# A change to a kernel

A Trainium2 kernel in Tile. Each change is traced through the code before it is run; then its result is given, and at the end why.

## The inputs

From the reference program:

~~~python
D_MODEL = 1024
BATCH = 1
SEQ = 512
DEPTH = 2
CHUNK = 64
N_META = 16
Q_BLOCK = 128
PAD = Q_BLOCK - N_META
N_A_LAYERS = DEPTH // 2
N_B_LAYERS = DEPTH - N_A_LAYERS
RMS_EPS = 1e-6
GN_EPS = 1e-5
ROPE_THETA = 10000.0
MASK_VALUE = -1e30
RET_HEADS = 4
RET_QK_DIM = D_MODEL // RET_HEADS
RET_V_DIM = 2 * D_MODEL // RET_HEADS
RET_IN = 2 * RET_HEADS * RET_QK_DIM + 2 * RET_HEADS * RET_V_DIM
MLA_HEADS = 8
MLA_NOPE = 128
MLA_ROPE = 64
MLA_V = 128
MLA_Q_RANK = 768
MLA_KV_RANK = 512
FFN_HIDDEN = ((8 * D_MODEL + 3 * 256 - 1) // (3 * 256)) * 256
kernel_name = "yoco_retention_mla_meta_chunk_causal_trunk"
_drawn_inputs = setup_inputs
def setup_inputs(seed: int = 0) -> dict:
    key = jax.random.key(seed)
    ks = jax.random.split(key, 24)
    f32 = jnp.float32
    res = (2 * DEPTH) ** -0.5
    def w(k, shape, fan_in, scale=1.0):
        return jax.random.normal(k, shape, f32) * (fan_in ** -0.5) * scale
    def gain(k, shape):
        return 1.0 + 0.02 * jax.random.normal(k, shape, f32)
    return {
        "x": jax.random.normal(ks[0], (BATCH, SEQ, D_MODEL), f32),
        "meta": jax.random.normal(ks[1], (N_META, D_MODEL), f32),
        "norm_mix_g": gain(ks[2], (DEPTH, D_MODEL)),
        "norm_ffn_g": gain(ks[3], (DEPTH, D_MODEL)),
        "ret_w_in": w(ks[4], (N_A_LAYERS, D_MODEL, RET_IN), D_MODEL),
        "ret_gn_g": gain(ks[5], (N_A_LAYERS, RET_HEADS * RET_V_DIM)),
        "ret_w_o": w(ks[6], (N_A_LAYERS, RET_HEADS * RET_V_DIM, D_MODEL), RET_HEADS * RET_V_DIM, res),
        "mla_norm_kv_g": gain(ks[7], (D_MODEL,)),
        "mla_w_kv_a": w(ks[8], (D_MODEL, MLA_KV_RANK + MLA_ROPE), D_MODEL),
        "mla_kv_a_norm_g": gain(ks[9], (MLA_KV_RANK,)),
        "mla_w_kv_b": w(ks[10], (MLA_KV_RANK, MLA_HEADS * (MLA_NOPE + MLA_V)), MLA_KV_RANK),
        "mla_w_q_a": w(ks[11], (N_B_LAYERS, D_MODEL, MLA_Q_RANK), D_MODEL),
        "mla_q_a_norm_g": gain(ks[12], (N_B_LAYERS, MLA_Q_RANK)),
        "mla_w_q_b": w(ks[13], (N_B_LAYERS, MLA_Q_RANK, MLA_HEADS * (MLA_NOPE + MLA_ROPE)), MLA_Q_RANK),
        "mla_w_o": w(ks[14], (N_B_LAYERS, MLA_HEADS * MLA_V, D_MODEL), MLA_HEADS * MLA_V, res),
        "ffn_w1": w(ks[15], (DEPTH, D_MODEL, FFN_HIDDEN), D_MODEL),
        "ffn_w3": w(ks[16], (DEPTH, D_MODEL, FFN_HIDDEN), D_MODEL),
        "ffn_w2": w(ks[17], (DEPTH, FFN_HIDDEN, D_MODEL), FFN_HIDDEN, res),
        "final_g": gain(ks[18], (D_MODEL,)),
    }
def setup_inputs(seed=0):
    import zlib
    import numpy as np
    out = dict(_drawn_inputs(seed))
    spreads = {}
    factors = {'norm_mix_g': 4.311,
     'norm_ffn_g': 5.255,
     'ret_gn_g': 8.0,
     'mla_norm_kv_g': 8.0,
     'mla_kv_a_norm_g': 8.0,
     'mla_q_a_norm_g': 8.0,
     'final_g': 2.907}
    for name, (base, spread) in spreads.items():
        noise = np.random.default_rng([zlib.crc32(name.encode()), seed]).standard_normal(out[name].shape)
        drawn = base * np.exp(spread * noise) if base else spread * noise
        out[name] = __import__('jax').numpy.asarray(drawn.astype(out[name].dtype))
    for name, factor in factors.items():
        out[name] = (out[name] * factor).astype(out[name].dtype)
    return out
~~~

## The kernel

This version passes the check below. Parts that the changes do not touch are left out, as marked.

~~~python
from contextlib import ExitStack
from functools import partial
import numpy as np
import concourse.bacc as bacc
import concourse.bass as bass
import concourse.tile as tile
from concourse import mybir
from concourse.bass_utils import run_bass_kernel_spmd
F32 = mybir.dt.float32
F32R = mybir.dt.float32r
BF16 = mybir.dt.bfloat16
AF = mybir.ActivationFunctionType
ALU = mybir.AluOpType
AX = mybir.AxisListType
PSUM = bass.MemoryType.PSUM
P = 128
D = 1024
KD = D // P
SEQ = 512
META = 16
T = SEQ + META
HT = T // 2
CHUNK = 64
RH = 4
RDV = 512
MH = 8
NOPE = 128
ROPE = 64
QRANK = 768
KVRANK = 512
HID = 2816
KH = HID // P
XOFF = 144
TW = XOFF + SEQ
RMS_EPS = 1e-6
GN_EPS = 1e-5
MASK = -1e30
WC = 1024
WP = 512
EW = 4 * HT
RET_SLOTS = 45
MLA_SLOTS = 53
PARTS = (3, 3, 3, 2)
Q1, Q2, Q3, Q4, Q5, Q6, Q7 = 0, 1, 2, 6, 5, 4, 3
GAINS = {"mix0": (0, 8), "ffn0": (8, 8), "kv": (16, 8), "mix1": (24, 8), "ffn1": (32, 8),
         "final": (40, 8), "kva": (48, 4), "qa": (52, 6), "gn": (58, 16)}
NG = 74
FILL = ((0, 0, 2, 1, 2), (2, 0, 2, 0, 1), (1, 0, 2, 2, 1), (1, 0, 1, 1, 2),
        (0, 1, 1, 1, 2), (1, 1, 1, 1, 2), (0, 1, 2, 2, 2), (0, 1, 0, 2, 2))
def drain(steps):
    for _ in steps:
        pass
class Pieces:
    def __init__(self, tiles):
        self.tiles = tiles
    def __getitem__(self, key):
        rows, c = key
        i = c.start // WP
        return self.tiles[i][rows, c.start - i * WP : c.stop - i * WP]
class Filler:
    def __init__(self, work):
        self.work = work
    def step(self):
        while self.work:
            first = next(iter(self.work))
            try:
                return next(self.work[first])
            except StopIteration:
                del self.work[first]
    def steps(self, n):
        for _ in range(n):
            self.step()
    def until(self, name):
        while name in self.work:
            first = next(iter(self.work))
            drain(self.work.pop(first))
class Head:
    def __init__(self, k, n, kn, v, vi, qn, qr, krh, krl):
        self.k, self.nc = k, k.nc
        self.kn, self.v, self.vi, self.qn, self.qr, self.krh, self.krl = kn, v, vi, qn, qr, krh, krl
        self.p = [None] * 4
        self.pm = k.meta_p[n % 2]
    def scores(self, i):
        nc = self.nc
        scale = (NOPE + ROPE) ** -0.5
# ... lines 86 to 88 left out
        ps = self.k.ps()
        spans = [(0, max(nk, 256))] if nk <= 512 else [(0, HT), (HT, HT)]
        for b, (c0, w) in enumerate(spans):
# ... lines 92 to 101 left out
        one = len(spans) == 1
# ... lines 103 to 105 left out
        mx = self.k.small.tile([P, 4], F32, tag="mx", name=self.k.name("mx"))
# ... lines 107 to 109 left out
        nc.vector.reciprocal(out=mx[:, 3:4], in_=mx[:, 2:3])
        nc.vector.tensor_scalar(out=p[:, :nk], in0=p[:, :nk], scalar1=mx[:, 3:4], scalar2=None, op0=ALU.mult)
    def weights(self, i):
        k, nc, p = self.k, self.nc, self.p[i]
        qs = slice(i * P, (i + 1) * P)
        if i == 0:
            self.ph, self.pl = ([k.wide(F32R)[:, : 2 * SEQ].rearrange("p (j q) -> p j q", j=2) for _ in range(2)]
                                for _ in range(2))
            for z in (self.ph, self.pl):
                nc.vector.memset(z[1].bitcast(F32)[:, 1, 256:384], 0.0)
        pt = k.ps()
        for j in range(i + 1):
            nc.tensor.transpose(pt[:, j * P : (j + 1) * P], p[:, META + j * P : META + (j + 1) * P], k.ident)
        nc.tensor.transpose(pt[:META, 512 : 512 + P], p[:, :META], k.ident)
        ptv = pt[:, : (i + 1) * P].rearrange("p (j q) -> p j q", q=P)
        for j in range(0, i + 1, 2):
            js = slice(0, min(2, i + 1 - j))
            k.split(self.ph[j // 2][:, js, qs], self.pl[j // 2][:, js, qs], ptv[:, j : min(j + 2, i + 1)])
        k.stacked(self.pm[:, qs], pt[:META, 512 : 512 + P], 64)
# ... lines 129 to 139 left out
        hi, lo = k.slot(F32R), k.slot(F32R)
        k.split(hi[:, :SEQ], lo[:, :SEQ], po[:, :SEQ])
        return hi, lo
class Kernel:
    def __init__(self, ctx, tc, a):
        self.tc, self.nc, self.a = tc, tc.nc, a
        nc = self.nc
        self.cp = ctx.enter_context(tc.tile_pool(name="const", bufs=1))
        self.small = ctx.enter_context(tc.tile_pool(name="small", bufs=6))
        self.tp = ctx.enter_context(tc.tile_pool(name="temps", bufs=4))
        self.open = {}
        self.n = 0
    def name(self, s):
        self.n += 1
        return f"{s}_{self.n}"
    def pool(self, name, side="left", bufs=1, space=None):
        kw = {"space": space} if space else {}
        self.n += 1
        c = self.tc.tile_pool(name=f"{name}{self.n}", bufs=bufs, side=side, reuse_waits="tile", **kw)
        self.open[name] = c
        return c.__enter__()
    def shut(self, *names):
        for n in names:
            self.open.pop(n).__exit__(None, None, None)
    def slot(self, dtype=F32, pool=None):
        return (pool or self.sp).tile([P, T], dtype, tag="slot", name=self.name("s"))
    def temp(self):
        return self.tp.tile([P, T], F32, tag="tmp", name=self.name("t"))
    def wide(self, dtype=F32):
        return self.tp.tile([P, EW], dtype, tag="wide", name=self.name("e"))
    def bank(self):
        return self.pp.tile([P, 512], F32, tag="bk", name=self.name("bk"))
    def ps(self):
        return self.pp.tile([P, 1024], F32, tag="ps", name=self.name("ps"))
    def const(self, shape, dtype=F32, name=None, src=None, eng=None):
        t = self.cp.tile(shape, dtype, tag=name, name=name)
        if src is not None:
            (eng or self.nc.gpsimd).dma_start(out=t, in_=src)
        return t
    @staticmethod
    def halves(ps):
        return ps.rearrange("p (h c) -> p h c", h=2)[:, :, :HT]
    @staticmethod
    def two(x):
        return x.rearrange("p (h c) -> p h c", h=2)
    def view(self, ps, full):
        return self.halves(ps) if full else ps[:, :SEQ]
    def cols(self, x, full):
        return self.two(x[:, :T]) if full else x[:, :SEQ]
    def tt(self, out, a, b, op):
        self.nc.vector.tensor_tensor(out=out, in0=a, in1=b, op=op)
    def split(self, hi, lo, src):
        self.nc.scalar.copy(out=hi, in_=src)
        self.tt(lo, src, hi.bitcast(F32), ALU.subtract)
    def stacked(self, dst, src, lo_at):
        hi_at = 96 - lo_at
        self.nc.scalar.copy(out=dst[:META], in_=src)
        self.tt(dst[lo_at : lo_at + META], src, dst[:META].bitcast(F32), ALU.subtract)
        self.nc.scalar.copy(out=dst[hi_at : hi_at + META], in_=src)
    def split_scaled(self, hi, lo, src, scale):
        self.nc.scalar.activation(out=hi, in_=src, func=AF.Copy, scale=scale)
        self.nc.vector.scalar_tensor_tensor(
            out=lo, in0=src, scalar=scale, in1=hi.bitcast(F32), op0=ALU.mult, op1=ALU.subtract)
    def weight_tiles(self, n=WC):
        hi, lo = zip(*(self.ring() for _ in range(-(-n // WP))))
        return self.raw(), Pieces(hi), Pieces(lo)
    def raw(self):
        return self.wp.tile([P, self.wide_raw], F32, tag="raw", name=self.name("raw"))
    def weight_pool(self, wide_raw, raws, rings):
        self.wide_raw, self.rings = wide_raw, rings
        self.wp = self.pool("wp", bufs=raws)
    def ring(self):
        return tuple(self.wp.tile([P, WP], F32R, tag=t, name=self.name(t), bufs=self.rings) for t in ("whi", "wlo"))
    def weights(self, src, n=WC):
        raw, hi, lo = self.weight_tiles(n)
        self.nc.sync.dma_start(out=raw[:, :n], in_=src)
        for c0 in range(0, n, WP):
            c = slice(c0, min(n, c0 + WP))
            self.split(hi[:, c], lo[:, c], raw[:, c])
        return hi, lo
    def mm(self, ps, w, x, first, last, full):
        mm = self.nc.tensor.matmul
        for i, (p, q) in enumerate(((0, 0), (0, 1), (1, 0))):
            s, e = first and i == 0, last and i == 2
            if full:
                for h in range(2):
                    mm(ps[:, h * 512 : h * 512 + HT], w[p], x[q][:, h * HT : (h + 1) * HT], start=s, stop=e)
            else:
                mm(ps[:, :SEQ], w[p], x[q], start=s, stop=e)
    def gemm(self, src, m0, nm, x, full, chunk_k=8, evac=None, mid=None, mid_at=0):
        nk = len(x)
        for m in range(m0, m0 + nm):
            ps = self.ps()
            for k0 in range(0, nk, chunk_k):
                k1 = min(nk, k0 + chunk_k)
                hi, lo = self.weights(src[m][:, k0 * P : k1 * P], (k1 - k0) * P)
                for k in range(k0, k1):
                    c = slice((k - k0) * P, (k - k0 + 1) * P)
                    self.mm(ps, (hi[:, c], lo[:, c]), self.pair(x[k], full), k == 0, k == nk - 1, full)
            if mid and m == m0 + mid_at:
                mid()
            evac(m, ps)
            yield
    def pair(self, x, full):
        n = T if full else SEQ
        return x[0][:, :n], x[1][:, :n]
    def square_add(self, acc, x, first):
        if first:
            self.nc.scalar.activation(out=acc, in_=x, func=AF.Square)
        else:
            t = self.temp()
            tv = t[:, : acc.shape[-1]]
            self.nc.scalar.activation(out=tv, in_=x, func=AF.Square)
            self.tt(acc, acc, tv, ALU.add)
    def parted(self, acc, full):
        n = T if full else SEQ
        hi, lo = self.slot(F32R), self.slot(F32R)
        self.split(hi[:, :n], lo[:, :n], acc[:, :n])
        return hi, lo
    def colsum(self, acc, full):
        ps = self.ps()
        n, w = (T, HT) if full else (SEQ, SEQ)
        one, acc = (self.ones_r, acc) if isinstance(acc, tuple) else (self.ones, (acc,))
        for i, z in enumerate(acc):
            for h in range(n // w):
                self.nc.tensor.matmul(ps[:, h * 512 : h * 512 + w], one, z[:, h * w : (h + 1) * w],
                                      start=i == 0, stop=i == len(acc) - 1)
        return ps
    def rstd(self, r, acc, n, eps, full):
        self.root(r, self.colsum(acc, full), n, eps, full)
    def root(self, r, ps, n, eps, full):
        rv = self.cols(r, full)
        self.nc.scalar.activation(out=rv, in_=self.view(ps, full), func=AF.Sqrt, scale=1.0 / n, bias=eps)
        w = T if full else SEQ
        self.nc.vector.reciprocal(out=r[:, :w], in_=r[:, :w])
    def g(self, name, i):
        o = GAINS[name][0] + i
        return self.gains[:, o : o + 1]
    def run(self):
        nc, a = self.nc, self.a
        self.h = [self.const([P, T], name=f"h{k}") for k in range(KD)]
        self.gains = self.const([P, P], name="gains", src=a["gains"], eng=nc.sync)
        self.ones = self.const([P, P], name="ones")
        nc.vector.memset(self.ones, 1.0)
        self.ones_r = self.const([P, P], F32R, name="ones_r")
        nc.vector.memset(self.ones_r.bitcast(F32), 1.0)
        self.eps_rms = self.const([P, 1], name="eps_rms")
        nc.vector.memset(self.eps_rms, RMS_EPS)
        self.eps_gn = self.const([P, 1], name="eps_gn")
        nc.vector.memset(self.eps_gn, GN_EPS)
        self.acc = self.const([P, T], name="acc")
        self.r = self.const([P, T], name="r")
        self.yp = self.pool("yp", "right", 8)
        self.weight_pool(3 * WP, 2, 5)
        self.metas("rm", KD)
        self.pp = self.pool("pp", bufs=4, space=PSUM)
        self.sp = self.pool("sp", bufs=RET_SLOTS)
        self.retention()
        self.shut("pp", "yp")
        self.hp = self.pool("hp", "right", 4)
        self.ffn(0, True)
        self.shut("hp", "wp")
        self.weight_pool(2 * WP, 3, 6)
        self.metas("mm", 4)
        self.pp = self.pool("pp", bufs=4, space=PSUM)
        self.sp = self.pool("sp", bufs=MLA_SLOTS)
        self.mla()
        self.shut("pp", "sp", "mm", "wp")
        self.weight_pool(3 * WP, 2, 5)
        self.xp = self.pool("xp", bufs=4)
        self.hp = self.pool("hp", "right", 4)
        for k in range(KD):
            self.prep_ffn(1, k)
        self.ffn(1, False)
        self.shut("hp", "wp")
    def metas(self, name, n):
        pool = self.pool(name)
        make = lambda t, shape: pool.tile(shape, F32R, tag=t, name=self.name(t))
        self.meta_v = [make(f"meta_v{i}", [80, RDV]) for i in range(2)]
        self.meta_p = [make(f"meta_p{i}", [80, T]) for i in range(2)]
        self.xm = make("xm", [P, n, 48])
        for z in self.meta_v + self.meta_p + [self.xm]:
            self.nc.vector.memset(z.bitcast(F32), 0.0)
    def prep(self, k, name, acc, full):
        v = self.h[k] if full else self.h[k][:, META:]
        n = T if full else SEQ
        hi, lo = self.slot(F32R), self.slot(F32R)
        self.split_scaled(hi[:, :n], lo[:, :n], v, self.g(name, k))
        if acc is not None:
            self.square_add(acc[:, :n], v, k == 0)
        return hi, lo
    def prep_ffn(self, layer, k):
        full = layer == 0
        n = T if full else SEQ
        v = self.h[k] if full else self.h[k][:, META:]
        if k == 0:
            self.x = []
        if k % 2 == 0:
            self.vv = self.wide()[:, : 2 * n].rearrange("p (i c) -> p i c", i=2)
        self.nc.scalar.activation(out=self.vv[:, k % 2], in_=v, func=AF.Copy, scale=self.g(f"ffn{layer}", k))
        self.square_add(self.acc[:, :n], v, k == 0)
        if k % 2:
            self.x.append(self.operands(self.xp, self.vv, n // 2))
    def prep_mla(self, k):
        if k == 0:
            self.x, self.xq = [], []
        self.x.append(self.prep(k, "kv", self.acc, True))
        self.xq.append(self.prep(k, "mix1", None, False))
    def retention(self):
        nc, a = self.nc, self.a
        src = (a["w_k"][0], a["w_k"][1], a["w_q"][0])
        w = []
        for i in range(2):
            raw, hi, lo = self.weight_tiles()
            w.append([[t[:, h * 512 : (h + 1) * 512] for t in (raw, hi, lo)] for h in range(2)])
        w.append([[self.slot()[:, :512], self.slot(F32R)[:, :512], self.slot(F32R)[:, :512]] for h in range(2)])
        (nc.gpsimd).dma_start(out=self.h[0], in_=a["xT"][:, 0])
        for z, y in zip(w, src):
            nc.sync.dma_start(out=z[0][0][:, 0:512], in_=y[:, 0:512])
        (nc.gpsimd).dma_start(out=self.h[1], in_=a["xT"][:, 1])
        (nc.gpsimd).dma_start(out=self.h[2], in_=a["xT"][:, 2])
        (nc.gpsimd).dma_start(out=self.h[3], in_=a["xT"][:, 3])
        for z, y in zip(w, src):
            nc.sync.dma_start(out=z[1][0][:, 0:512], in_=y[:, 512:1024])
        (nc.gpsimd).dma_start(out=self.h[4], in_=a["xT"][:, 4])
        (nc.gpsimd).dma_start(out=self.h[5], in_=a["xT"][:, 5])
        (nc.gpsimd).dma_start(out=self.h[6], in_=a["xT"][:, 6])
        (nc.gpsimd).dma_start(out=self.h[7], in_=a["xT"][:, 7])
        pk, pq = [self.ps(), self.ps()], [self.ps()]
        x = []
        acc = self.slot()
        for k in range(KD):
            c = slice(k % 4 * P, (k % 4 + 1) * P)
            x.append(self.prep(k, "mix0", None, True))
            for ps, z in zip(pk + pq, w):
                raw, hi, lo = z[k // 4]
                self.split(hi[:, c], lo[:, c], raw[:, c])
                self.mm(ps, (hi[:, c], lo[:, c]), x[k], k == 0, k == KD - 1, True)
            self.square_add(acc, self.h[k], k == 0)
        ct, st = self.slot(), self.slot()
        nc.gpsimd.dma_start(out=ct, in_=a["trig"][:, 0])
        nc.gpsimd.dma_start(out=st, in_=a["trig"][:, 1])
        drain(self.gemm(a["w_q"], 1, 1, x, True, evac=lambda m, ps: pq.append(ps)))
        k, q = self.rotate(pk, ct, st), self.rotate(pq, ct, st)
        values = self.ret_values(0, x)
        next(values)
        self.meta_tiles(x)
        r = self.slot()
        ps = self.colsum(acc, True)
# ... lines 389 to 394 left out
        for lo, hi, n in ((0, 4, P), (4, 5, META)):
            nc.vector.tensor_scalar(out=rc[:n, lo:hi], in0=pc[:n, lo:hi], scalar1=1.0 / D, scalar2=RMS_EPS,
                                    op0=ALU.mult, op1=ALU.add)
        nc.vector.reciprocal(out=rc, in_=rc)
# ... lines 399 to 426 left out
            def silu_gate(m, ps):
                t = self.temp()
                self.tt(self.two(t), self.halves(ps), self.two(r), ALU.mult)
                s = self.slot()
                nc.scalar.activation(out=s, in_=t, func=AF.Silu)
                gate.append(s)
# ... lines 433 to 439 left out
        self.xp = self.pool("xp", bufs=4)
        drain(project)
    def rotate(self, got, c, s):
        p1, p2 = (self.halves(p) for p in got)
        out = []
        for u, w, op in ((c, s, ALU.subtract), (s, c, ALU.add)):
            m1, m2 = self.slot(), self.temp()
            self.tt(self.two(m1), p1, self.two(u), ALU.mult)
            self.tt(self.two(m2), p2, self.two(w), ALU.mult)
            self.tt(m1, m1, m2, op)
            out.append(m1)
        return out
    def meta_tiles(self, x):
        for k, z in enumerate(x):
            for i in range(2):
                self.nc.scalar.copy(out=self.xm[:, k, 32 * i : 32 * i + META], in_=z[i].bitcast(F32)[:, :META])
    def token_rows(self, x, xm, w, j, out):
        mm = self.nc.tensor.matmul
        ps = self.ps()
        last = len(x) - 1
# ... lines 460 to 473 left out
        self.nc.scalar.copy(out=t, in_=ps[32:48, :256])
# ... lines 475 to 527 left out
        mm = self.nc.tensor.matmul
# ... lines 529 to 547 left out
    def group_norm(self, hd, o, gate, y):
# ... lines 549 to 562 left out
        late = hd < RH - 1
# ... lines 564 to 568 left out
        for vt in range(4):
            while len(gate) <= vt:
                yield
            nc.vector.scalar_tensor_tensor(out=o[vt], in0=o[vt], scalar=self.g("gn", 4 * hd + vt), in1=rs,
                                           op0=ALU.mult, op1=ALU.mult)
            self.tt(o[vt], o[vt], gate[vt], ALU.mult)
            pool = self.yp if hd == RH - 1 else None
            hi, lo = self.slot(F32R, pool), self.slot(F32R, pool)
            self.split(hi, lo, o[vt])
            y.append((hi, lo))
    def ret_project(self, hd, y):
        for mp in range(KD // 2):
            hi, lo = self.weights(self.a["w_ro"][hd, mp])
            for i in range(2):
                m = 2 * mp + i
                ps = self.ps()
                for k in range(4):
                    c = slice((i * 4 + k) * P, (i * 4 + k + 1) * P)
                    self.mm(ps, (hi[:, c], lo[:, c]), y[k], k == 0, k == 3, True)
                hv = self.two(self.h[m])
                self.tt(hv, self.halves(ps), hv, ALU.add)
                if hd == RH - 1:
                    self.prep_ffn(0, m)
                yield
    def operands(self, pool, vv, w):
        nc = self.nc
        add = nc.gpsimd.tensor_tensor
        xp = pool.tile([P, 7, 2, HT], F32R, tag="xp", name=self.name("xp"))
        tm = self.wide()[:, : 4 * w].rearrange("p (j c) -> p j c", j=4)
        (b11, b12), (b21, b22) = ((vv[:, i, :w], vv[:, i, w : 2 * w]) for i in range(2))
        add(out=tm[:, 2], in0=b12, in1=b11, op=ALU.subtract)
        add(out=tm[:, 0], in0=b12, in1=b22, op=ALU.subtract)
        add(out=tm[:, 1], in0=b22, in1=tm[:, 2], op=ALU.subtract)
        add(out=tm[:, 3], in0=b21, in1=tm[:, 1], op=ALU.subtract)
        self.split(xp[:, 0:2, 0, :w], xp[:, 0:2, 1, :w], vv[:, :, :w])
        self.split(xp[:, 3:7, 0, :w], xp[:, 3:7, 1, :w], tm)
        self.split_scaled(xp[:, 2, 0, :w], xp[:, 2, 1, :w], b22, -1.0)
        return xp
    def factors(self, src, n):
        nc = self.nc
        raw = self.raw()
        s1, s2, s3 = (self.wp.tile([P, WP], F32, tag=t, name=self.name(t), bufs=1)[:, :n] for t in ("s1", "s2", "s3"))
        nc.sync.dma_start(out=s3, in_=src[:, 3 * n : 4 * n])
        nc.sync.dma_start(out=raw[:, : 3 * n], in_=src[:, : 3 * n])
        a11, a12, a22 = (raw[:, i * n : (i + 1) * n] for i in range(3))
        nc.gpsimd.tensor_tensor(out=s1, in0=s3, in1=a22, op=ALU.add)
        nc.gpsimd.tensor_tensor(out=s3, in0=s3, in1=a11, op=ALU.add)
        for j, z in enumerate((a11, s3, s2, s1, a12, a22, s2)):
            if j == 2:
                nc.gpsimd.tensor_tensor(out=s2, in0=s1, in1=a11, op=ALU.add)
            if j == 6:
                nc.gpsimd.tensor_tensor(out=s2, in0=s2, in1=a12, op=ALU.add)
            hi, lo = (t[:, :n] for t in self.ring())
            self.split(hi, lo, z)
            yield hi, lo
    def quad(self, src, xs, w):
        nc = self.nc
        n = len(xs) * P
        fac = self.factors(src, n)
        ev = self.wide()[:, : 4 * w].rearrange("p (j c) -> p j c", j=4)
        q1, u2, u3 = ev[:, 0], ev[:, 1], ev[:, 2]
        def product(bank, j, first, last):
            wt = next(fac)
            for k, xp in enumerate(xs):
                c = slice(k * P, (k + 1) * P)
                for i, (p, q) in enumerate(((0, 0), (0, 1), (1, 0))):
                    nc.tensor.matmul(bank[:, :w], wt[p][:, c], xp[:, j, q, :w], start=first and k == 0 and i == 0,
                                     stop=last and k == len(xs) - 1 and i == 2, skip_group_check=True)
        a, b, c, d = (self.bank() for _ in range(4))
        product(a, 0, True, False)
        nc.scalar.copy(out=q1, in_=a[:, :w])
        product(d, 3, True, False)
        product(b, 4, True, True)
        self.tt(u2, b[:, :w], q1, ALU.subtract)
        self.tt(u3, d[:, :w], u2, ALU.add)
        product(c, 5, True, False)
        c2 = self.temp()[:, : 2 * w]
        self.tt(c2[:, w:], c[:, :w], u3, ALU.add)
        product(a, 1, False, True)
        product(d, 6, False, True)
        self.tt(c2[:, :w], d[:, :w], u2, ALU.add)
        product(c, 2, False, True)
        self.tt(u3, c[:, :w], u2, ALU.add)
        return a[:, :w], u3, c2
    def ffn(self, layer, full):
        nc, a = self.nc, self.a
        self.pp = self.pool("bk", bufs=8, space=PSUM)
        w = HT if full else SEQ // 2
        n = 2 * w
        x, r, acc = self.x, self.r, self.acc[:, :n]
        hid = []
        vv = None
        def rstd():
            for h in range(2):
                c = slice(h * w, (h + 1) * w)
                ps = self.bank()
                nc.tensor.matmul(ps[:, :w], self.ones, acc[:, c], start=True, stop=True)
                nc.scalar.activation(out=r[:, c], in_=ps[:, :w], func=AF.Sqrt, scale=1.0 / D, bias=self.eps_rms[:, 0:1])
            nc.vector.reciprocal(out=r[:, :n], in_=r[:, :n])
        def up(m):
            nonlocal vv
            c11, c12, c2 = self.quad(a[f"w13_{layer}"][m], x, w)
            if m == 0:
                rstd()
            c1 = self.temp()[:, :n]
            self.tt(c1[:, :w], c11, r[:, :w], ALU.mult)
            nc.vector.scalar_tensor_tensor(out=c1[:, w:], in0=c12, scalar=-1.0, in1=r[:, w:n], op0=ALU.mult, op1=ALU.mult)
            self.tt(c2, c2, r[:, :n], ALU.mult)
            nc.scalar.activation(out=c1, in_=c1, func=AF.Silu)
            if m % 2 == 0:
                vv = self.wide()[:, : 2 * n].rearrange("p (i c) -> p i c", i=2)
            nc.gpsimd.tensor_tensor(out=vv[:, m % 2], in0=c1, in1=c2, op=ALU.mult)
            if m % 2:
                hid.append(self.operands(self.hp, vv, w))
        def down(part, xs, last):
            for q in range(KD // 2):
                c11, c12, c2 = self.quad(a[f"w2_{layer}_{part}"][q], xs, w)
                h1, h2 = (z if full else z[:, META:] for z in self.h[2 * q : 2 * q + 2])
                self.tt(h1[:, :w], c11, h1[:, :w], ALU.add)
                self.tt(h1[:, w:], h1[:, w:], c12, ALU.subtract)
                self.tt(h2, h2, c2, ALU.add)
                if last and not full:
                    for m in (2 * q, 2 * q + 1):
                        self.square_add(acc, self.h[m][:, META:], m == 0)
        m = 0
        for part, size in enumerate(PARTS):
            end = 2 * sum(PARTS[: part + 1])
            ahead = 1 if part < len(PARTS) - 1 else 0
            while m < end + ahead:
                up(m)
                m += 1
            xs, hid[:] = hid[:size], hid[size:]
            last = part == len(PARTS) - 1
            if last:
                self.shut("xp")
            down(part, xs, last)
        if not full:
            rstd()
            for k in range(KD):
                hv = self.h[k][:, META:]
                nc.vector.scalar_tensor_tensor(out=hv, in0=hv, scalar=self.g("final", k), in1=r[:, :n],
                                               op0=ALU.mult, op1=ALU.mult)
                nc.sync.dma_start(out=a["outT"][:, k], in_=hv)
        self.shut("bk")
    def mla(self):
        nc, a = self.nc, self.a
        for k in range(KD):
            self.prep_mla(k)
        acc, xkv, xq = self.parted(self.acc, True), self.x, self.xq
        r = self.r
        ktr = self.slot()
        nc.gpsimd.dma_start(out=ktr, in_=a["ktrig"])
        qtr = [self.slot(), self.slot()]
        for i in range(2):
            nc.gpsimd.dma_start(out=qtr[i][:, :SEQ], in_=a["qtrig"][:, i])
        self.ident = self.const([P, P], name="ident", src=a["ident"])
        self.ma = self.const([P, P], BF16, name="ma")
        nc.vector.memset(self.ma, 0.0)
        nc.vector.memset(self.ma[0:1, 0:CHUNK], 1.0)
        self.mb = self.const([P, CHUNK], BF16, name="mb")
        nc.vector.memset(self.mb, 0.0)
# ... lines 730 to 732 left out
        def evac_kv(m, ps):
            t = self.slot()
            self.tt(self.two(t), self.halves(ps), self.two(r), ALU.mult)
            craw.append(t)
            if m < 4:
                self.square_add(kacc, t, m == 0)
        def evac_q(m, ps):
            z = self.slot()
            self.tt(z[:, :SEQ], ps[:, :SEQ], r[:, META:], ALU.mult)
            qraw.append(z)
            self.square_add(qacc[:, :SEQ], z[:, :SEQ], m == 0)
# ... lines 744 to 760 left out
        for _ in steps:
# ... lines 762 to 782 left out
        def query(n):
            def evac(m, ps):
                hi, lo = self.slot(F32R), self.slot(F32R)
                self.split(hi[:, :SEQ], lo[:, :SEQ], ps[:, :SEQ])
                qn[n] = hi, lo
            yield from self.gemm(a["w_qbn"], n, 1, cq, False, evac=evac)
        def rotary(g):
            got = []
            steps = self.gemm(a["w_qbr"], 2 * g, 2, cq, False, evac=lambda m, ps: got.append(ps[:, :SEQ]))
            yield next(steps)
            next(steps)
            qrope[g] = [self.slot(F32R) for _ in range(4)]
            yield from self.rotate_queries(got, qtr, qrope[g])
# ... lines 796 to 809 left out
        first, second = keys_values(0), keys_values(1)
# ... lines 811 to 814 left out
        for i, _ in enumerate(norm):
# ... lines 816 to 853 left out
        drain(project([2, 3], 1))
    def normed(self, raw, acc, name, n, full, out):
        w = T if full else SEQ
        r = self.slot()
        self.rstd(r, acc, n, self.eps_rms[:, 0:1], full)
        yield
        for k, z in enumerate(raw):
            self.nc.vector.scalar_tensor_tensor(out=z[:, :w], in0=z[:, :w], scalar=self.g(name, k), in1=r[:, :w],
                                                op0=ALU.mult, op1=ALU.mult)
            hi, lo = self.slot(F32R), self.slot(F32R)
            self.split(hi[:, :w], lo[:, :w], z[:, :w])
            out.append((hi, lo))
            yield
    def mla_values(self, pr, ckv, out):
        w = self.weights(self.a["w_kbv"][pr])
        w = [[u[:, k * 256 : (k + 1) * 256] for u in w] for k in range(4)]
        v = [(self.slot(F32R), self.slot(F32R)) for _ in range(2)]
        for j in range(5):
            if j < 4:
                c = (j % 2) * 256
                out.append([u[:, c : c + 256] for u in v[j // 2]])
            else:
                out.append(self.meta_v[pr // 2][:, pr % 2 * 256 : (pr % 2 + 1) * 256])
            self.token_rows(ckv, self.xm, w, j, out[j])
            yield
    def rotate_queries(self, got, tr, heads):
        p1, p2 = got
        c, s = (z[:, :SEQ] for z in tr)
        parts = []
        for u, w, op in ((c, s, ALU.subtract), (s, c, ALU.add)):
            m1, m2 = self.slot()[:, :SEQ], self.slot()[:, :SEQ]
            self.tt(m1, p1, u, ALU.mult)
            self.tt(m2, p2, w, ALU.mult)
            parts.append((m1, m2, op))
        for half, (m1, m2, op) in enumerate(parts):
            self.tt(m1, m1, m2, op)
            hi, lo = (self.slot(F32R)[:, :SEQ] for _ in range(2))
            self.split(hi, lo, m1)
            for j in range(4):
                to, of = half * 32, slice(32 * j, 32 * j + 32)
                self.nc.scalar.copy(out=heads[j][to : to + 32, :SEQ], in_=m1[of])
                self.nc.gpsimd.dma_start(out=heads[j][64 + to : 96 + to, :SEQ], in_=lo[of])
                if j % 2:
                    yield
def _blocks(w, cols=P):
    k, m = w.shape
    return np.ascontiguousarray(
        w.reshape(k // P, P, m // cols, cols).transpose(2, 1, 0, 3)).reshape(m // cols, P, k // P * cols)
def _pair(w1, w2):
    half = [z.reshape(-1, 2, P, P).transpose(1, 2, 0, 3).reshape(2, P, -1) for z in (w1, w2)]
    return np.ascontiguousarray(np.concatenate([half[0][0], half[0][1], half[1][1], half[1][0]], 1))
def _angles(dim):
    inv = np.float32(1.0) / (np.float32(10000.0) ** (np.arange(0, dim, 2, dtype=np.float32) / np.float32(dim)))
    ang = np.arange(T, dtype=np.float32)[None, :] * inv.astype(np.float32)[:, None]
    return np.cos(ang).astype(np.float32), np.sin(ang).astype(np.float32)
def _constants():
    c, s = _angles(256)
    trig = np.stack([c, s], 1)
    c, s = _angles(ROPE)
    ktrig = np.concatenate([c, c, -s, s], 0)
    qtrig = np.stack([np.tile(c[:, META:], (4, 1)), np.tile(s[:, META:], (4, 1))], 1)
    gamma = 1.0 - 2.0 ** (-5.0 - np.arange(RH))
    m = np.arange(P)[:, None]
    x = np.arange(-XOFF, SEQ)[None, :]
    seen = x // CHUNK >= m // CHUNK
    decay = np.where(seen[None], gamma[:, None, None] ** np.abs(x - m)[None], 0.0) / 16.0
    t = np.arange(T)[None, :]
    mm = np.arange(META)[:, None]
    decay_meta = gamma[:, None, None] ** np.abs(t - mm)[None] / 16.0
    f = lambda z: np.ascontiguousarray(z, dtype=np.float32)
    return {"trig": f(trig), "ktrig": f(ktrig), "qtrig": f(qtrig), "decay": f(decay),
            "decay_meta": f(decay_meta), "ident": np.eye(P, dtype=np.float32)}
# ... lines 926 to 944 left out
        for part, size in enumerate(PARTS):
# ... lines 946 to 949 left out
    r1, r2 = wk[:, KVRANK : KVRANK + 32], wk[:, KVRANK + 32 :]
# ... lines 951 to 963 left out
def kernel(**inputs):
    arrays = _arrays(inputs)
    nc = bacc.Bacc("TRN2", target_bir_lowering=False, num_devices=1)
    a = {k: nc.dram_tensor(k, v.shape, mybir.dt.from_np(v.dtype), kind="ExternalInput").ap()
         for k, v in arrays.items()}
    a["outT"] = nc.dram_tensor("outT", (P, KD, SEQ), F32, kind="ExternalOutput").ap()
    with tile.TileContext(nc) as tc:
        with ExitStack() as ctx:
            Kernel(ctx, tc, a).run()
    r = run_bass_kernel_spmd(nc, [arrays], core_ids=[0])
    out = np.asarray(r.results[0]["outT"]).transpose(1, 0, 2).reshape(D, SEQ)
    return np.ascontiguousarray(out.T)[None]
~~~

## The check

Each version is built for the chip and then run in the instruction-level simulator with its race detector on. The run must end, and the outputs must be finite and agree with the reference within bounds. A version can fail by a data race, a semaphore race, a deadlock, NaN or inf, wrong values, a read of memory that it has not written, or a refusal by the build. The simulator fills memory that was never written with NaN and refuses most reads of bytes that still belong to an earlier tile. Tile gives a tile its slot at its first write; tiles of one tag take their slots in the order in which the code first writes them, while other ready work may be reordered; a deadlock over slots is found when the kernel is built. The race detector takes semaphore waits and drains, with what follows from them, as order. Queue order serves between TensorE's matmuls and transposes, except in the row-tile case below; on another engine it does not order a compute instruction's write after an earlier compute instruction's read, whatever the distance. It also counts as data races, when nothing orders them, two engines on one PSUM bank and 32-partition quadrant, reads included; two matmuls from different row tiles of one tiling mode into one bank and quadrant; and two Pool instructions in which different Q7 cores both read or both write the same 16 partitions, the cores being counted from each operand's start partition. A wait on an engine's compute instruction covers its earlier compute instructions. Most reads of SBUF or PSUM bytes last written under another tensor's name are refused, padding included.

## Change 1, to the kernel above

~~~diff
--- before.py
+++ after.py
@@ -36,12 +36,12 @@
 GN_EPS = 1e-5
 MASK = -1e30
 WC = 1024
-WP = 512
+RING = 3
 EW = 4 * HT
 RET_SLOTS = 45
 MLA_SLOTS = 53
 PARTS = (3, 3, 3, 2)
-Q1, Q2, Q3, Q4, Q5, Q6, Q7 = 0, 1, 2, 6, 5, 4, 3
+Q1, Q2, Q3, Q7, Q6, Q5, Q4 = range(7)
 GAINS = {"mix0": (0, 8), "ffn0": (8, 8), "kv": (16, 8), "mix1": (24, 8), "ffn1": (32, 8),
          "final": (40, 8), "kva": (48, 4), "qa": (52, 6), "gn": (58, 16)}
 NG = 74
@@ -50,13 +50,6 @@
 def drain(steps):
     for _ in steps:
         pass
-class Pieces:
-    def __init__(self, tiles):
-        self.tiles = tiles
-    def __getitem__(self, key):
-        rows, c = key
-        i = c.start // WP
-        return self.tiles[i][rows, c.start - i * WP : c.stop - i * WP]
 class Filler:
     def __init__(self, work):
         self.work = work
@@ -200,22 +193,13 @@
         self.nc.scalar.activation(out=hi, in_=src, func=AF.Copy, scale=scale)
         self.nc.vector.scalar_tensor_tensor(
             out=lo, in0=src, scalar=scale, in1=hi.bitcast(F32), op0=ALU.mult, op1=ALU.subtract)
-    def weight_tiles(self, n=WC):
-        hi, lo = zip(*(self.ring() for _ in range(-(-n // WP))))
-        return self.raw(), Pieces(hi), Pieces(lo)
-    def raw(self):
-        return self.wp.tile([P, self.wide_raw], F32, tag="raw", name=self.name("raw"))
-    def weight_pool(self, wide_raw, raws, rings):
-        self.wide_raw, self.rings = wide_raw, rings
-        self.wp = self.pool("wp", bufs=raws)
     def ring(self):
-        return tuple(self.wp.tile([P, WP], F32R, tag=t, name=self.name(t), bufs=self.rings) for t in ("whi", "wlo"))
+        return [self.wp.tile([P, WC], dt, tag=t, name=self.name(t))
+                for t, dt in (("raw", F32), ("whi", F32R), ("wlo", F32R))]
     def weights(self, src, n=WC):
-        raw, hi, lo = self.weight_tiles(n)
-        self.nc.sync.dma_start(out=raw[:, :n], in_=src)
-        for c0 in range(0, n, WP):
-            c = slice(c0, min(n, c0 + WP))
-            self.split(hi[:, c], lo[:, c], raw[:, c])
+        raw, hi, lo = (z[:, :n] for z in self.ring())
+        self.nc.sync.dma_start(out=raw, in_=src)
+        self.split(hi, lo, raw)
         return hi, lo
     def mm(self, ps, w, x, first, last, full):
         mm = self.nc.tensor.matmul
@@ -289,29 +273,24 @@
         nc.vector.memset(self.eps_gn, GN_EPS)
         self.acc = self.const([P, T], name="acc")
         self.r = self.const([P, T], name="r")
+        self.wp = self.pool("wp", bufs=RING)
         self.yp = self.pool("yp", "right", 8)
-        self.weight_pool(3 * WP, 2, 5)
         self.metas("rm", KD)
         self.pp = self.pool("pp", bufs=4, space=PSUM)
         self.sp = self.pool("sp", bufs=RET_SLOTS)
         self.retention()
         self.shut("pp", "yp")
-        self.hp = self.pool("hp", "right", 4)
         self.ffn(0, True)
-        self.shut("hp", "wp")
-        self.weight_pool(2 * WP, 3, 6)
         self.metas("mm", 4)
         self.pp = self.pool("pp", bufs=4, space=PSUM)
         self.sp = self.pool("sp", bufs=MLA_SLOTS)
         self.mla()
-        self.shut("pp", "sp", "mm", "wp")
-        self.weight_pool(3 * WP, 2, 5)
+        self.shut("pp", "sp", "mm")
         self.xp = self.pool("xp", bufs=4)
-        self.hp = self.pool("hp", "right", 4)
         for k in range(KD):
             self.prep_ffn(1, k)
         self.ffn(1, False)
-        self.shut("hp", "wp")
+        self.shut("wp")
     def metas(self, name, n):
         pool = self.pool(name)
         make = lambda t, shape: pool.tile(shape, F32R, tag=t, name=self.name(t))
@@ -349,18 +328,17 @@
         nc, a = self.nc, self.a
         src = (a["w_k"][0], a["w_k"][1], a["w_q"][0])
         w = []
-        for i in range(2):
-            raw, hi, lo = self.weight_tiles()
-            w.append([[t[:, h * 512 : (h + 1) * 512] for t in (raw, hi, lo)] for h in range(2)])
-        w.append([[self.slot()[:, :512], self.slot(F32R)[:, :512], self.slot(F32R)[:, :512]] for h in range(2)])
+        for i in range(3):
+            z = self.ring()
+            w.append([[t[:, h * 512 : (h + 1) * 512] for t in z] for h in range(2)])
         (nc.gpsimd).dma_start(out=self.h[0], in_=a["xT"][:, 0])
         for z, y in zip(w, src):
-            nc.sync.dma_start(out=z[0][0][:, 0:512], in_=y[:, 0:512])
+            nc.sync.dma_start(out=z[0][0], in_=y[:, 0:512])
         (nc.gpsimd).dma_start(out=self.h[1], in_=a["xT"][:, 1])
         (nc.gpsimd).dma_start(out=self.h[2], in_=a["xT"][:, 2])
         (nc.gpsimd).dma_start(out=self.h[3], in_=a["xT"][:, 3])
         for z, y in zip(w, src):
-            nc.sync.dma_start(out=z[1][0][:, 0:512], in_=y[:, 512:1024])
+            nc.sync.dma_start(out=z[1][0], in_=y[:, 512:1024])
         (nc.gpsimd).dma_start(out=self.h[4], in_=a["xT"][:, 4])
         (nc.gpsimd).dma_start(out=self.h[5], in_=a["xT"][:, 5])
         (nc.gpsimd).dma_start(out=self.h[6], in_=a["xT"][:, 6])
@@ -591,119 +569,152 @@
                     self.prep_ffn(0, m)
                 yield
     def operands(self, pool, vv, w):
-        nc = self.nc
-        add = nc.gpsimd.tensor_tensor
+        add = self.nc.gpsimd.tensor_tensor
         xp = pool.tile([P, 7, 2, HT], F32R, tag="xp", name=self.name("xp"))
         tm = self.wide()[:, : 4 * w].rearrange("p (j c) -> p j c", j=4)
         (b11, b12), (b21, b22) = ((vv[:, i, :w], vv[:, i, w : 2 * w]) for i in range(2))
-        add(out=tm[:, 2], in0=b12, in1=b11, op=ALU.subtract)
-        add(out=tm[:, 0], in0=b12, in1=b22, op=ALU.subtract)
-        add(out=tm[:, 1], in0=b22, in1=tm[:, 2], op=ALU.subtract)
-        add(out=tm[:, 3], in0=b21, in1=tm[:, 1], op=ALU.subtract)
-        self.split(xp[:, 0:2, 0, :w], xp[:, 0:2, 1, :w], vv[:, :, :w])
-        self.split(xp[:, 3:7, 0, :w], xp[:, 3:7, 1, :w], tm)
-        self.split_scaled(xp[:, 2, 0, :w], xp[:, 2, 1, :w], b22, -1.0)
+        t7, t6, t5, t4 = (tm[:, q - Q7] for q in (Q7, Q6, Q5, Q4))
+        add(out=t5, in0=b11, in1=b12, op=ALU.subtract)
+        add(out=t6, in0=b22, in1=t5, op=ALU.add)
+        add(out=t7, in0=b22, in1=b12, op=ALU.subtract)
+        add(out=t4, in0=t6, in1=b21, op=ALU.subtract)
+        for q, z in ((slice(Q1, Q3), vv[:, :, :w]), (Q3, b22), (slice(Q7, 7), tm)):
+            self.split(xp[:, q, 0, :w], xp[:, q, 1, :w], z)
         return xp
     def factors(self, src, n):
         nc = self.nc
-        raw = self.raw()
-        s1, s2, s3 = (self.wp.tile([P, WP], F32, tag=t, name=self.name(t), bufs=1)[:, :n] for t in ("s1", "s2", "s3"))
-        nc.sync.dma_start(out=s3, in_=src[:, 3 * n : 4 * n])
-        nc.sync.dma_start(out=raw[:, : 3 * n], in_=src[:, : 3 * n])
-        a11, a12, a22 = (raw[:, i * n : (i + 1) * n] for i in range(3))
-        nc.gpsimd.tensor_tensor(out=s1, in0=s3, in1=a22, op=ALU.add)
-        nc.gpsimd.tensor_tensor(out=s3, in0=s3, in1=a11, op=ALU.add)
-        for j, z in enumerate((a11, s3, s2, s1, a12, a22, s2)):
-            if j == 2:
-                nc.gpsimd.tensor_tensor(out=s2, in0=s1, in1=a11, op=ALU.add)
-            if j == 6:
-                nc.gpsimd.tensor_tensor(out=s2, in0=s2, in1=a12, op=ALU.add)
-            hi, lo = (t[:, :n] for t in self.ring())
-            self.split(hi, lo, z)
-            yield hi, lo
-    def quad(self, src, xs, w):
+        two = lambda z: z[:, : 2 * n].rearrange("p (j c) -> p j c", j=2)
+        one = lambda j: src[:, j * n : (j + 1) * n]
+        tiles = [self.ring() for _ in range(3)]
+        tiles[1][0] = self.wx.tile([P, WC], F32, tag="raw2", name=self.name("raw2"), bufs=1)
+        (r1, h1, l1), (r2, h2, l2), (r3, h3, l3) = ([two(z) for z in t] for t in tiles)
+        r4, h4, l4 = (self.wx.tile([P, WC // 2], dt, tag=t, name=self.name(t), bufs=2)[:, :n]
+                      for t, dt in (("raw4", F32), ("whi4", F32R), ("wlo4", F32R)))
+        nc.sync.dma_start(out=r1, in_=src[:, : 2 * n].rearrange("p (j c) -> p j c", j=2))
+        nc.sync.dma_start(out=r3[:, 0], in_=one(1))
+        nc.sync.dma_start(out=r2[:, 1], in_=one(2))
+        nc.sync.dma_start(out=r4, in_=one(3))
+        nc.gpsimd.dma_start(out=r1[:, 1], in_=one(3), accum_op=ALU.add)
+        nc.gpsimd.dma_start(out=r3[:, 0], in_=one(0), accum_op=ALU.add)
+        nc.vector.scalar_tensor_tensor(out=r2[:, 0], in0=r1[:, 0], scalar=-1.0, in1=r1[:, 1],
+                                       op0=ALU.mult, op1=ALU.subtract)
+        self.split(h1, l1, r1)
+        self.tt(r3[:, 1], r2[:, 1], r2[:, 0], ALU.subtract)
+        self.split(h2, l2, r2)
+        self.split(h3, l3, r3)
+        self.split(h4, l4, r4)
+        return {Q1: (h1[:, 0], l1[:, 0]), Q5: (h1[:, 1], l1[:, 1]), Q6: (h2[:, 0], l2[:, 0]),
+                Q2: (h2[:, 1], l2[:, 1]), Q7: (h3[:, 0], l3[:, 0]), Q3: (h3[:, 1], l3[:, 1]), Q4: (h4, l4)}
+    def quad(self, src, xs, w, done):
         nc = self.nc
-        n = len(xs) * P
-        fac = self.factors(src, n)
-        ev = self.wide()[:, : 4 * w].rearrange("p (j c) -> p j c", j=4)
-        q1, u2, u3 = ev[:, 0], ev[:, 1], ev[:, 2]
-        def product(bank, j, first, last):
-            wt = next(fac)
+        fac = self.factors(src, len(xs) * P)
+        ps = self.pp4[self.nq % 2]
+        self.nq += 1
+        a, b, d, c = (ps[:, j, :w] for j in range(4))
+        def product(bank, q, first, last):
+            wt = fac[q]
             for k, xp in enumerate(xs):
-                c = slice(k * P, (k + 1) * P)
-                for i, (p, q) in enumerate(((0, 0), (0, 1), (1, 0))):
-                    nc.tensor.matmul(bank[:, :w], wt[p][:, c], xp[:, j, q, :w], start=first and k == 0 and i == 0,
+                cs = slice(k * P, (k + 1) * P)
+                for i, (p, r) in enumerate(((0, 0), (0, 1), (1, 0))):
+                    nc.tensor.matmul(bank, wt[p][:, cs], xp[:, q, r, :w], start=first and k == 0 and i == 0,
                                      stop=last and k == len(xs) - 1 and i == 2, skip_group_check=True)
-        a, b, c, d = (self.bank() for _ in range(4))
-        product(a, 0, True, False)
-        nc.scalar.copy(out=q1, in_=a[:, :w])
-        product(d, 3, True, False)
-        product(b, 4, True, True)
-        self.tt(u2, b[:, :w], q1, ALU.subtract)
-        self.tt(u3, d[:, :w], u2, ALU.add)
-        product(c, 5, True, False)
-        c2 = self.temp()[:, : 2 * w]
-        self.tt(c2[:, w:], c[:, :w], u3, ALU.add)
-        product(a, 1, False, True)
-        product(d, 6, False, True)
-        self.tt(c2[:, :w], d[:, :w], u2, ALU.add)
-        product(c, 2, False, True)
-        self.tt(u3, c[:, :w], u2, ALU.add)
-        return a[:, :w], u3, c2
+        product(a, Q1, True, False)
+        nc.scalar.copy(out=b, in_=a)
+        product(c, Q5, True, True)
+        q5 = self.temp()[:, :w]
+        nc.scalar.copy(out=q5, in_=c)
+        self.flush()
+        product(b, Q6, False, False)
+        nc.scalar.copy(out=d, in_=b)
+        product(a, Q2, False, True)
+        product(d, Q7, False, False)
+        product(b, Q3, False, False)
+        self.tt(ps[:, 1::2, :w], ps[:, 1:3, :w], q5[:, None, :].to_broadcast([P, 2, w]), ALU.add)
+        def rest():
+            product(d, Q4, False, False)
+            done(ps[:, 0:2, :w], ps[:, 2:4, :w])
+        self.late = rest
+    def flush(self):
+        if self.late:
+            late, self.late = self.late, None
+            late()
     def ffn(self, layer, full):
         nc, a = self.nc, self.a
-        self.pp = self.pool("bk", bufs=8, space=PSUM)
+        pool = self.pool("bk", bufs=1, space=PSUM)
+        self.pp4 = [pool.tile([P, 4, 512], F32, tag=f"b{i}", name=f"b{i}_{layer}") for i in range(2)]
+        self.nq, self.late = 0, None
         w = HT if full else SEQ // 2
         n = 2 * w
+        for z in self.pp4:
+            for j in (1, 2):
+                any_x = self.x[0][:, 0].rearrange("p a c -> p (a c)")[:, :512]
+                nc.tensor.matmul(z[:, j], self.ones_r, any_x, start=True, stop=False, skip_group_check=True)
+        self.wx = self.pool("wx", "right")
+        self.hp = self.pool("hp", "right", 3)
         x, r, acc = self.x, self.r, self.acc[:, :n]
         hid = []
         vv = None
+        rn = None
         def rstd():
+            nonlocal rn
             for h in range(2):
                 c = slice(h * w, (h + 1) * w)
-                ps = self.bank()
+                ps = self.pp4[1][:, 3]
                 nc.tensor.matmul(ps[:, :w], self.ones, acc[:, c], start=True, stop=True)
                 nc.scalar.activation(out=r[:, c], in_=ps[:, :w], func=AF.Sqrt, scale=1.0 / D, bias=self.eps_rms[:, 0:1])
             nc.vector.reciprocal(out=r[:, :n], in_=r[:, :n])
+            rn = self.acc[:, :n]
+            nc.scalar.activation(out=rn, in_=r[:, :n], func=AF.Copy, scale=-1.0)
+        rv, nv = (z[:, :n].rearrange("p (h c) -> p h c", h=2) for z in (r, self.acc))
         def up(m):
-            nonlocal vv
-            c11, c12, c2 = self.quad(a[f"w13_{layer}"][m], x, w)
+            def done(c1, c2):
+                nonlocal vv
+                t = self.temp()[:, :n].rearrange("p (h c) -> p h c", h=2)
+                self.tt(t, c1, rv, ALU.mult)
+                nc.scalar.activation(out=t, in_=t, func=AF.Silu)
+                u = self.temp()[:, :n].rearrange("p (h c) -> p h c", h=2)
+                self.tt(u, c2, t, ALU.mult)
+                if m % 2 == 0:
+                    vv = self.wide()[:, : 2 * n].rearrange("p (i c) -> p i c", i=2)
+                nc.gpsimd.tensor_tensor(out=vv[:, m % 2].rearrange("p (h c) -> p h c", h=2), in0=u, in1=nv, op=ALU.mult)
+                if m % 2:
+                    hid.append(self.operands(self.hp, vv, w))
+            self.quad(a[f"w13_{layer}"][m], x, w, done)
             if m == 0:
                 rstd()
-            c1 = self.temp()[:, :n]
-            self.tt(c1[:, :w], c11, r[:, :w], ALU.mult)
-            nc.vector.scalar_tensor_tensor(out=c1[:, w:], in0=c12, scalar=-1.0, in1=r[:, w:n], op0=ALU.mult, op1=ALU.mult)
-            self.tt(c2, c2, r[:, :n], ALU.mult)
-            nc.scalar.activation(out=c1, in_=c1, func=AF.Silu)
-            if m % 2 == 0:
-                vv = self.wide()[:, : 2 * n].rearrange("p (i c) -> p i c", i=2)
-            nc.gpsimd.tensor_tensor(out=vv[:, m % 2], in0=c1, in1=c2, op=ALU.mult)
-            if m % 2:
-                hid.append(self.operands(self.hp, vv, w))
         def down(part, xs, last):
             for q in range(KD // 2):
-                c11, c12, c2 = self.quad(a[f"w2_{layer}_{part}"][q], xs, w)
-                h1, h2 = (z if full else z[:, META:] for z in self.h[2 * q : 2 * q + 2])
-                self.tt(h1[:, :w], c11, h1[:, :w], ALU.add)
-                self.tt(h1[:, w:], h1[:, w:], c12, ALU.subtract)
-                self.tt(h2, h2, c2, ALU.add)
-                if last and not full:
-                    for m in (2 * q, 2 * q + 1):
-                        self.square_add(acc, self.h[m][:, META:], m == 0)
+                def done(c1, c2, q=q):
+                    h1, h2 = ((z[:, :T] if full else z[:, META:]).rearrange("p (h c) -> p h c", h=2)
+                              for z in self.h[2 * q : 2 * q + 2])
+                    self.tt(h1, c1, h1, ALU.add)
+                    self.tt(h2, h2, c2, ALU.subtract)
+                    if last and not full:
+                        for m in (2 * q, 2 * q + 1):
+                            self.square_add(acc, self.h[m][:, META:], m == 0)
+                self.quad(a[f"w2_{layer}_{part}"][q], xs, w, done)
         m = 0
         for part, size in enumerate(PARTS):
             end = 2 * sum(PARTS[: part + 1])
-            ahead = 1 if part < len(PARTS) - 1 else 0
-            while m < end + ahead:
+            last = part == len(PARTS) - 1
+            while m < end + (not last):
                 up(m)
                 m += 1
+            if last:
+                self.flush()
+                self.shut("xp")
             xs, hid[:] = hid[:size], hid[size:]
-            last = part == len(PARTS) - 1
-            if last:
-                self.shut("xp")
+            assert len(xs) == size
             down(part, xs, last)
+        self.flush()
+        self.shut("hp", "wx")
         if not full:
-            rstd()
+            for h in range(2):
+                c = slice(h * w, (h + 1) * w)
+                ps = self.pp4[0][:, 0]
+                nc.tensor.matmul(ps[:, :w], self.ones, acc[:, c], start=True, stop=True)
+                nc.scalar.activation(out=r[:, c], in_=ps[:, :w], func=AF.Sqrt, scale=1.0 / D, bias=self.eps_rms[:, 0:1])
+            nc.vector.reciprocal(out=r[:, :n], in_=r[:, :n])
             for k in range(KD):
                 hv = self.h[k][:, META:]
                 nc.vector.scalar_tensor_tensor(out=hv, in0=hv, scalar=self.g("final", k), in1=r[:, :n],
@@ -901,7 +912,7 @@
         w.reshape(k // P, P, m // cols, cols).transpose(2, 1, 0, 3)).reshape(m // cols, P, k // P * cols)
 def _pair(w1, w2):
     half = [z.reshape(-1, 2, P, P).transpose(1, 2, 0, 3).reshape(2, P, -1) for z in (w1, w2)]
-    return np.ascontiguousarray(np.concatenate([half[0][0], half[0][1], half[1][1], half[1][0]], 1))
+    return np.ascontiguousarray(np.concatenate([half[0][0], half[1][0], half[0][1], half[1][1]], 1))
 def _angles(dim):
     inv = np.float32(1.0) / (np.float32(10000.0) ** (np.arange(0, dim, 2, dtype=np.float32) / np.float32(dim)))
     ang = np.arange(T, dtype=np.float32)[None, :] * inv.astype(np.float32)[:, None]
~~~

### Trace

1. Diff, in order.
- Constants: `WP` goes, `RING = 3`; the Q numbering becomes Q1,Q2,Q3,Q7,Q6,Q5,Q4 = 0..6.
- `Pieces`, `weight_tiles`, `raw`, `weight_pool` go; `ring()` gives tiles raw/whi/wlo `[P, 1024]`, and `weights` splits all n at once.
- `run`: one `wp` pool lives for the whole kernel; `hp` moves into `ffn`.
- `retention`: its three first weights come from `ring()`.
- `operands`: new signs, `xp` `[P,7,2,HT]`.
- `factors`: tags raw2, raw4, whi4, wlo4 in `wx`, accumulating DMAs, a dict result.
- `quad`: two 4-bank PSUM tiles, seeds copied by ScalarE, the tail deferred in `self.late`.
- `ffn`: priming matmuls on banks 1 and 2, `hp` bufs 3, -rstd kept in `acc`, new `done` closures.
- `_pair`: block order a11, a21, a12, a22.

2. Space. `wp` was 12288 + 2·10240 + 6144 = 38912 B in the ffn phases and 12288 + 24576 = 36864 B in mla. It is now 3·3·4096 = 36864 B. `wx` holds 4096 + 2·3·2048 = 16384 B, and `hp` goes from 4·14784 = 59136 B to 44352 B. Together the ffn needs 97600 B against 98048 B before, so it shrinks. PSUM: 2 tiles of 4 banks make 8, all that exist.

3. Retention takes 3 rings, filling all slots of each tag. The next user is `gemm(a["w_q"], 1, 1, ...)`, traced after the matmuls on those tiles, so the releases precede it. `weights` slices to `:n`, and gemm indexes inside n.

4. Algebra. `r1` = (a11, a21), then `accum_op=ALU.add` of `one(3)` gives s1 = a21+a22. `r3[:,0]` = a21+a11. `r2[:,0]` = -(a11+s1), `r2[:,1]` = a12, and `r3[:,1]` = a12+a11+s1. Operands: t5 = b11-b12, t6 = b22+b11-b12, t7 = b22-b12, t4 = t6-b21. Running `quad`:
- a = a11·b11, then + a12·b21 = C11.
- b = a11·b11 - (a11+s1)·t6, copied to d, then + (a12+a11+s1)·b22 + q5. The b21 terms are absent, the b11 terms cancel, and b12 and b22 leave a11·b12 + a12·b22 = C12.
- d = seed + (a21+a11)·t7, and c = d + q5 = -C22. The same d + a22·t4 gives -C21.
In `up`, the product is multiplied by `nv` = -rstd; in `down`, `self.tt(h2, h2, c2, ALU.subtract)`. The signs agree. The old code computed from the same a21 and a22 blocks and returned +C2 from them, so whatever signs the partly omitted `_arrays` uses carry over.

5. Does `self.tt(ps[:, 1::2, :w], ps[:, 1:3, :w], ...)` overwrite an input early? Trip 0 reads and writes bank 1 at the same element; trip 1 reads bank 2 and writes bank 3. One input is PSUM, the other SBUF, which is legal.

6. Do the `start=False` products add onto ScalarE's seed? The Trainium skill's PSUM page says that engine writes leave the written bits alone and a matmul adds where the bit is set. Banks 1 and 2 are primed with `start=True` on 512 columns; later starts go only to bank 0 (Q1, and layer 1's final norm) and bank 3 (Q5, `rstd`), and a start clears only its own bank. The bits stay set, so the seeds survive.

7. The deferred tail: quad m+1 traces its splits into whi/wlo before `rest` of quad m. `rest` reads only `fac[Q4]` = `h4, l4`, which have `bufs=2`, so quad m+1 uses the other slot. The three ring pairs have had all their reads traced by then. The unused raw tile of `tiles[1]` is never written and so takes no slot.

8. `hp` with 3 slots. Part 0: ups 0..6, and done(5) runs inside quad(6), so `hid` holds 3. down(0) flushes done(6). Its last tail runs in quad(7), before done(7) in quad(8) writes the fourth operand tile, so all reads of the first three precede it. Part 2 ends with up(18), which runs done(17): 3 tiles again. Last part: up(21), then `self.flush()` runs done(21), leaving 2; `shut("xp")` follows. The assert holds, and no slot cycle appears. Temps: q5, t and u make three live of four.

9. `rn` overwrites `self.acc` after the colsum matmuls read it. In layer 1 the last part's `square_add(..., m == 0)` rewrites acc after all the ups are flushed. mla rewrites it at k = 0 as well. Tile orders these accesses on the same tile. The accumulating DMAs go out on gpsimd, the queue the DMA page requires for them, and they follow plain loads of the same tile, so Tile orders those too.

10. The priming matmul's moving operand: `any_x = self.x[0][:, 0].rearrange("p a c -> p (a c)")[:, :512]`. The tile is `[P, 7, 2, HT]` with HT = 264, so index 0 flattens to 528 columns: hi at 0..263, lo at 264..527. The read covers columns 0..511.
- Layer 0: `prep_ffn` passes n//2 = 264, and `self.split(xp[:, q, 0, :w], xp[:, q, 1, :w], z)` fills 0..263 and 264..527. Every column is written.
- Layer 1: n = 512, so w = 256. The same split fills 0..255 and 264..519. Columns 256..263 are written by nobody, yet the read takes them.
Is there any other writer of `xp`? `operands` holds the only writes, all limited to `:w`. The product matmuls read `[:w]`, so before this change the gap was never read.

11. What lies in those 32 bytes per partition? Layer 1's `xp` pool opens after `shut("pp", "sp", "mm")`, just above `wp` on the left side, where `mm` and the 53 slots of `sp` lay. The first xp tile's gap at bytes 1024..1055 falls on bytes last written under an earlier tile's name (mm's tiles are memset). Such a read is refused. Had they been fresh, the read of unwritten bytes would be refused as well, before NaN could enter PSUM columns that the seeds partly overwrite, but this ground is used.

12. Weighing: the algebra, bits, slots and space close. The priming read in `ffn(1, False)` fails on every schedule, because no instruction writes columns 256..263 of the layer 1 tile. Layer 0 and mla should run through first. The forecast is a refused read of bytes that the tile has not written, at the first priming matmul of layer 1.

Verdict before the run: it reads memory that it has not written, or goes out of bounds (chance of passing: 4 in 100).

### Result

The version read memory that it had not written, or went out of bounds.

~~~text
RuntimeError: Attempt to read data for sbuf tensor xp_1846_12822 (id: 1516) accessed memory that's potentially conflicting with
  - xp_641_5125 (line 573, 
~~~

## Trying a fix

Step 10 found it: `xp_1846_12822` is the layer 1 operand tile whose columns 256..263 `any_x` reads. Line 573 is `xp = pool.tile(...)`, given for the older `xp_641_5125`, likely layer 0's; there the message is cut. Priming needs only the written `:w` columns.

~~~diff
--- before.py
+++ after.py
@@ -648,6 +648,6 @@
         for z in self.pp4:
             for j in (1, 2):
-                any_x = self.x[0][:, 0].rearrange("p a c -> p (a c)")[:, :512]
-                nc.tensor.matmul(z[:, j], self.ones_r, any_x, start=True, stop=False, skip_group_check=True)
+                any_x = self.x[0][:, 0, 0, :w]
+                nc.tensor.matmul(z[:, j, :w], self.ones_r, any_x, start=True, stop=False, skip_group_check=True)
         self.wx = self.pool("wx", "right")
         self.hp = self.pool("hp", "right", 3)
~~~

The operand now lies inside the hi half that `split` fills, 264 columns in layer 0 and 256 in layer 1. Every seed, product and read of banks 1 and 2 stays within `:w`, so the written bits still cover them. No tile, slot or byte count changes. The remaining risk is a fault later in layer 1 or in its values, which the refused read kept out of sight; layer 0's run of the same code makes that small. Chance of passing: 88 in 100.

The patched version passed the check.

The run confirms that, with the priming held to `:w`, the build and the simulation end and the outputs agree (not run on a chip). This cures the fault, because no instruction now reads the unwritten columns. No order is added and no part of the change is given up; priming still covers each column that the products use. That the older tile is layer 0's stays a likelihood. No other printed place reads `xp` past `:w`.

## Why change 1 failed

The deciding rule is the check's: most reads of bytes last written under another tensor's name are refused, padding included, whether or not the value matters later. Before the change no priming matmul existed, and the products read `xp` only up to `:w`, so the gap that a narrower layer leaves stayed unread.

On a chip the stale columns would reach only PSUM columns 256..263 of banks 1 and 2. Layer 1's seeds, products and evacuations there all stop at `:w`, so the code shows no harm to the output: only the checker objects (not run on a chip).

The trace in hindsight. The forecast was right, and step 10 decided it: its columns recount correctly. Step 11 is false where it speaks of "PSUM columns that the seeds partly overwrite": the gap feeds columns 256..263, while layer 1's seeds write 0..255, so none is overwritten. Step 11 is right that the gap held "bytes last written under an earlier tile's name"; only its pointer to mm's tiles as the owner was a guess. The message names an xp tile, and the memset of `meta_v` and `meta_p` reaches 80 partitions only; that the older xp tile still holds the partitions above those is likely, but the pool addresses are not printed. The patched version settles, in the simulator, the doubts on algebra, slots, space and seeds in steps 2 to 9. Step 4 leaned on the partly omitted `_arrays`.

To carry over. When a flattened slice of a padded tile is read, whether or not the values matter, compare its columns with what the writers fill at every width the function is called with, since a gap absent at w = 264 opens at w = 256.
